# A change to a kernel

A Trainium2 kernel in raw Bass. Each change is traced through the code before it is run; then its result is given, and at the end why.

## The inputs

From the reference program:

~~~python
D_MODEL = 1024
BATCH = 1
SEQ = 128
DEPTH = 1
DEC_BATCH = 1
DEC_SEQ = 512
PAST_LEN = 128
GRID_W = 64
CONV_WIDTH = D_MODEL // 2
DN_HEADS = 4
DN_DK = (D_MODEL // 2) // DN_HEADS
DN_DV = (D_MODEL // 2) // DN_HEADS
DN_KEY = DN_HEADS * DN_DK
DN_VAL = DN_HEADS * DN_DV
CHUNK = 64
D_FF = 2816
N_MOD = 9
EPS = 1e-6
PROJ_DIM = 3 * CONV_WIDTH + 2 * DN_KEY + 2 * DN_VAL + 4 * DN_HEADS
SPLITS = [CONV_WIDTH, 2 * CONV_WIDTH, 3 * CONV_WIDTH,
          3 * CONV_WIDTH + 2 * DN_KEY + DN_VAL,
          3 * CONV_WIDTH + 2 * DN_KEY + 2 * DN_VAL]
kernel_name = "hybrid_conv_gdn_macaron_diffusion_step"
_drawn_inputs = setup_inputs
def setup_inputs(seed: int = 0) -> dict:
    key = jax.random.key(seed)
    ks = jax.random.split(key, 24)
    nrm = lambda k, shape, s: jax.random.normal(k, shape, jnp.float32) * s
    gain = lambda k, shape: 1.0 + 0.02 * jax.random.normal(k, shape, jnp.float32)
    dt = jnp.exp(jax.random.uniform(ks[15], (DEPTH, 2, DN_HEADS), jnp.float32,
                                    np.log(1e-3), np.log(1e-1)))
    return {
        "x_prompt": nrm(ks[0], (BATCH, SEQ, D_MODEL), 1.0),
        "x_sample": nrm(ks[1], (DEC_BATCH, DEC_SEQ, D_MODEL), 1.0),
        "state_dn_fwd": nrm(ks[2], (DEC_BATCH, DEPTH, DN_HEADS, DN_DK, DN_DV), 1.0),
        "state_dn_bwd": nrm(ks[3], (DEC_BATCH, DEPTH, DN_HEADS, DN_DK, DN_DV), 1.0),
        "c": nrm(ks[4], (DEC_BATCH, D_MODEL), 1.0),
        "c_ctx": nrm(ks[5], (D_MODEL,), 1.0),
        "w_ada": nrm(ks[6], (DEPTH, D_MODEL, N_MOD * D_MODEL), 0.5 * D_MODEL ** -0.5),
        "b_ada": nrm(ks[7], (DEPTH, N_MOD * D_MODEL), 0.02),
        "norm_ffn1": gain(ks[8], (DEPTH, D_MODEL)),
        "w_ffn1_in": nrm(ks[9], (DEPTH, D_MODEL, 2 * D_FF), D_MODEL ** -0.5),
        "w_ffn1_out": nrm(ks[10], (DEPTH, D_FF, D_MODEL), D_FF ** -0.5),
        "norm_mix": gain(ks[11], (DEPTH, D_MODEL)),
        "w_mix_in": nrm(ks[12], (DEPTH, D_MODEL, PROJ_DIM), D_MODEL ** -0.5),
        "conv_w": nrm(ks[13], (DEPTH, 3, CONV_WIDTH), 3 ** -0.5),
        "dn_conv_w": nrm(ks[14], (DEPTH, 3, 2 * DN_KEY + DN_VAL), 3 ** -0.5),
        "dn_a_log": jnp.log(jax.random.uniform(ks[16], (DEPTH, 2, DN_HEADS), jnp.float32, 1.0, 16.0)),
        "dn_dt_bias": dt + jnp.log(-jnp.expm1(-dt)),
        "dn_norm": gain(ks[17], (DEPTH, DN_DV)),
        "w_mix_out": nrm(ks[18], (DEPTH, CONV_WIDTH + DN_VAL, D_MODEL), (CONV_WIDTH + DN_VAL) ** -0.5),
        "norm_ffn2": gain(ks[19], (DEPTH, D_MODEL)),
        "w_ffn2_in": nrm(ks[20], (DEPTH, D_MODEL, 2 * D_FF), D_MODEL ** -0.5),
        "w_ffn2_out": nrm(ks[21], (DEPTH, D_FF, D_MODEL), D_FF ** -0.5),
        "norm_final": gain(ks[22], (D_MODEL,)),
    }
def setup_inputs(seed=0):
    import zlib
    import numpy as np
    out = dict(_drawn_inputs(seed))
    spreads = {}
    factors = {'state_dn_bwd': 2.887,
     'norm_ffn1': 8.0,
     'dn_norm': 64.0,
     'norm_ffn2': 21.738,
     'norm_final': 7.935}
    for name, (base, spread) in spreads.items():
        noise = np.random.default_rng([zlib.crc32(name.encode()), seed]).standard_normal(out[name].shape)
        drawn = base * np.exp(spread * noise) if base else spread * noise
        out[name] = __import__('jax').numpy.asarray(drawn.astype(out[name].dtype))
    for name, factor in factors.items():
        out[name] = (out[name] * factor).astype(out[name].dtype)
    return out
~~~

## The kernel

This version passes the check below. Parts that the changes do not touch are left out, as marked.

~~~python
from contextlib import ExitStack
import numpy as np
import concourse.bass as bass
from concourse import mybir
F32 = mybir.dt.float32
F32R = mybir.dt.float32r
BF16 = mybir.dt.bfloat16
ALU = mybir.AluOpType
ACT = mybir.ActivationFunctionType
P = 128
D = 1024
KD = D // P
TP, TS = 128, 512
T = TP + TS
TH = T // 2
NC = T // P
FF = 2816
KF = FF // P
# ... lines 19 to 45 left out
OW = 512
NH = 8
NPL = KF - 2 * NH
OB = ((0, 4, 5, 6, 7), (1, 2, 3, 0, 4))
BX, BY, BZ, BW = (4, 5), (0, 1), (6, 7), (2, 3)
def p_four(k, j):
    return 4 * k + j
def p_left(k, j):
    return 4 * NH + 3 * k + j
def p_right(k, j):
    return 7 * NH + NPL + 2 * k + j
def p_plain(c, r):
    return (7 + 2 * c) * NH + NPL * c + r
# ... lines 59 to 108 left out
def hybrid_layer(nc, x_prompt, x_sample, state_f, state_b, c, c_ctx, w_ada, b_ada, norm1, w1i, w1o, norm_mix,
# ... lines 110 to 112 left out
    with ctx:
        sem = lambda name: ctx.enter_context(nc.semaphore(name))
        place = {"at": 16512}
        def sb(name, shape, dt, at=None):
            size = int(np.prod(shape[1:])) * (2 if dt == BF16 else 4)
            if at is None:
                at = place["at"]
                place["at"] += (size + 31) // 32 * 32
            return nc.alloc_sbuf_tensor_at(name, shape, dt, offset=at)
        x = sb("x", [P, KD, T], F32)
        at_h = place["at"]
        h_hi = sb("h_hi", [P, KD, T + 2], F32R)
        h_lo = sb("h_lo", [P, KD, T + 2], F32R)
        at_g = place["at"]
        place["at"] += 2 * 4 * KF * T
        at_wraw = place["at"]
        w_raw = sb("w_raw", [P, 2, KD * P], F32)
        at_whi = place["at"]
# ... lines 131 to 153 left out
        KB = 1024
# ... lines 155 to 174 left out
        B = 4 * T
# ... lines 176 to 214 left out
        sub = {name: sb("sub_" + name, [P, BS, BS], F32, at=at_g + 32 * B + 1024 * i)
               for i, name in enumerate(("u", "n", "x", "xt", "tmp", "mask"))}
        xx = sb("sub_xx", [P, 2, BS, BS], F32, at=at_ssq)
        neg2, tmp2 = (sb(n, [P, 2, BS, BS], F32, at=at_wraw + 2048 * i) for i, n in enumerate(("sub_n2", "sub_tmp2")))
# ... lines 219 to 224 left out
        spots = [at_g + 40 * B + 2048 * i for i in range(4)] + [at_h + 2048 * i for i in range(18)] + \
# ... lines 226 to 257 left out
        w3_hi = sb("w3_hi", [P, KD * P], F32R, at=at_h + 6 * 4 * (T + 2) + 16)
        w3_lo = sb("w3_lo", [P, KD * P], F32R, at=at_h + 4 * (KD + 6) * (T + 2) + 16)
# ... lines 260 to 263 left out
        yo_lo = sb("yo_lo", [P, 4, T], F32R, at=at_g + 28 * B)
        U1 = [sb(f"U1{a}", [P, OW], F32, at=at_h + 2 * KB * a) for a in range(2)]
        U3 = [sb(f"U3{a}", [P, OW], F32, at=at_h + 4 * KB + 2 * KB * a) for a in range(2)]
        yo = sb("yo", [P, NC, D], F32, at=at_h + 12 * KB)
        gb = sb("gb", [P, 2, D], F32, at=at_h + 32 * KB)
        assert 40 * KB <= 2 * 4 * KD * (T + 2)
# ... lines 270 to 276 stand in the diff
        at_x = 16512
        xs = sb("xs", [P, NH, OW], F32, at=at_x)
        xs_lo = sb("xs_lo", [P, NH, OW], F32R, at=at_x)
        gp_hi = sb("gp_hi", [P, NPL, T], F32R, at=at_x)
        at_far = at_g + KF * B
        gs_hi = sb("gs_hi", [P, NH, 4, 2 * P], F32R, at=at_far)
        s4_at = (at_x + 16 * KB, at_far + 32 * KB)
        s4 = [sb(f"s4_{i}", [P, 4, 2 * P], F32, at=at) for i, at in enumerate(s4_at)]
# ... lines 285 to 292 stand in the diff
        g2_lo = sb("g2_lo", [P, KF, T], F32R, at=at_g)
        g2_hi = sb("g2_hi", [P, KF, T], F32R, at=at_g + GB)
        hf = sb("hf", [P, KD, T], F32, at=at_g + 14 * B)
        xn = [sb(f"xn{i}", [P, T], F32, at=at_g + (12 + i) * B) for i in range(2)]
        xb = sb("xb", [P, KD, T], F32, at=at_g + 14 * B)
        d_xb = nc.dram_tensor("d_xb", [KD, P, T], F32).ap()
        d_gate = nc.dram_tensor("d_gate", [2, D], F32).ap()
        d_ws = nc.dram_tensor("d_ws", [4, NH, P, OW], F32).ap()
# ... lines 301 to 304 left out
        V = [{n: twin(f"{n}_{f}", [P, 4, TH], at_g + GB + 2 * VB * i, VB) for i, n in enumerate(names)}
             for f, names in enumerate((("T2", "T1", "T3", "T4"), ("T2", "T3", "T1", "T4")))]
        B11, B21, B22 = (twin(n, [P, 4, TH], at_h + 2 * VB * i, VB) for i, n in enumerate(("B11", "B21", "B22")))
        w_more = sb("w_more", [P, 2, KD * P], F32, at=at_h + 6 * VB)
        w_first = [sb(f"w_first{f}", [P, 2, KD * P], F32, at=at_g + NP[f] * B) for f in range(2)]
        assert 6 * VB + 8 * KD * P <= 2 * 4 * KD * (T + 2)
        at_ring = at_g + GB + 8 * VB
        S2, S3, S1 = (twin(n, [P, HW4], at_ring + 8 * HW4 * i, 4 * HW4) for i, n in enumerate(("S2", "S3", "S1")))
        S4f = sb("S4f", [P, HW4], F32, at=at_ring + 24 * HW4)
        assert 24 * HW4 + 4 * HW4 <= 2 * GB - GB - 8 * VB
        A11, A22 = (twin(n, [P, HW4], at_whi + 8 * HW4 * i, 4 * HW4) for i, n in enumerate(("A11", "A22")))
        A12, S4 = (twin(n, [P, HW4], at_wlo + 8 * HW4 * i, 4 * HW4) for i, n in enumerate(("A12", "S4")))
# ... lines 317 to 348 left out
        sum_rdy, oh_rdy, op_rdy, pr_done = sem("sum_rdy"), sem("oh_rdy"), sem("op_rdy"), sem("pr_done")
# ... lines 350 to 378 left out
        in_sel, st_sel, SEL_ST = pair("in_sel"), sem("st_sel"), 16 * 8
        st_lt, in_lt = sem("st_lt"), sem("in_lt")
        st_qk, in_ke, in_qk = (pair(n) for n in ("st_qk", "in_ke", "in_qk"))
        kg_rdy, qg_rdy, w_mm, wt_rdy, v_mm, vn_rdy, o_mm, o_read, s_mm, s_rdy = (pair(n) for n in (
            "kg_rdy", "qg_rdy", "w_mm", "wt_rdy", "v_mm", "vn_rdy", "o_mm", "o_read", "s_mm", "s_rdy"))
        osq_rdy, oq_rdy, osum, ort_rdy, orr_rdy, oz_rdy, ob_mm, on_rdy, yh_rdy, yl_rdy = (sem(n) for n in (
            "osq_rdy", "oq_rdy", "osum", "ort_rdy", "orr_rdy", "oz_rdy", "ob_mm", "on_rdy", "yh_rdy", "yl_rdy"))
# ... lines 386 to 392 stand in the diff
        ws_in, WS_IN = (in_sum, sem("ws_in")), 16 * 4 * NH
        nf_in, NF_IN = in_id, 16
        inverted, second_done = ((lambda t, i=i: (r_rdy, 6 + 2 * t + i + 1)) for i in range(2))
# ... lines 396 to 398 left out
        g_made = lambda f, i: (gp_rdy, i + (KF * f + 1))
        g_before = lambda f, s: g_made(f, s + (NP[f] - 1 - S0[f]))
        n_rdy, tsum = (lambda f, k: (vsum, 12 * f + k + 1)), (lambda f, n: (vsum, 12 * f + KD + n + 1))
        hf_rdy, th_rdy = (lambda f, k: (vhi, 17 * f + k + 1)), (lambda f, i: (vhi, 17 * f + KD + i + 1))
        tl_rdy = lambda f, i: (vlo, 7 * f + i + 1)
        SA0 = (0, NP[0])
        summed = lambda n: (cp_rdy, 2 * (n // KD) + 2) if n % KD == 0 else (ac_rdy, 14 * (n // KD) + 2 * (n % KD))
# ... lines 406 to 418 stand in the diff
                          view(d_xb[0, 0, P * t + 32 * b:], [[T, 32], [32 * T, D // 32], [1, 32]])).then_inc(in_rows, 16)
        PIECES = ((0, 0, TP, 0, 0), (0, TP, TH, 1, TP), (1, 0, TH, 1, TH))
        def strip_col(n):
# ... lines 422 to 451 left out
        def _(sp):
# ... lines 453 to 465 left out
            def load_half(n, j, col):
                if n >= ADA:
                    sp.wait_ge(ada_mm, n - ADA + 1)
                sp.dma_start(ada_w[:, n % ADA, :].rearrange("p (k f) -> p k f", k=2),
                             ada_v[:, 2 * j:2 * j + 2, col:col + D]).then_inc(ada_in[n % ADA], 16)
# ... lines 471 to 473 left out
            def load_columns(n):
                if n > 1:
                    sp.wait_ge(*summed(n - 2))
                sp.dma_start(raw_at(n)[:, :], ada_v[:, n % KD, (4 + n // KD) * D:(5 + n // KD) * D]
# ... lines 478 to 480 left out
            for j in range(2):
                load_quarter(j, j, D)
            for u in range(2):
                load_w(u, u, w_in_v[0][:, :, u * FF:u * FF + P], KD, wait=False)
            for j in range(2):
                load_quarter(2 + j, j, D + 512)
# ... lines 487 to 492 left out
            for half in range(2):
                for k in range(4):
                    load_ada(8 + 4 * half + k, k, 4 * half + k, 2 * D, 2 * D)
                    if k == 1:
                        for n in ((0, 1), (3,))[half]:
                            load_columns(n)
                load_in(half + 2)
                for n in ((2,), (4, 5, 6))[half]:
# ... lines 501 to 503 left out
            def load_out_columns(u0, src):
                for q in range(3 * KD):
                    k0, k1 = KO[q % 3]
                    load_w(u0 + q, q % 2, src[:, k0:k1, P * (q // 3):P * (q // 3) + P], k1 - k0)
                    if q == 2:
                        sp.wait_ge(op_rdy, 7 * SE[0])
                        sp.wait_ge(pr_done, 7 * SE[0])
# ... lines 511 to 515 left out
            def load_out_rows():
# ... lines 517 to 519 left out
                for n in range(R_ALL):
                    if n == 4:
                        sp.wait_ge(pr_done, LAST + 5)
                    if n == 6:
                        sp.wait_ge(*c12_rdy(SE[1] - 1))
                    if n >= 8:
# ... lines 526 to 532 stand in the diff
                        for j in range(2):
                            sp.dma_start(gb[:, j, :], d_gate[j:j + 1, :].to_broadcast([P, D])).then_inc(in_rows, 16)
                    if n >= 12 and n % 2 == 0 and (n - 12) // 2 < 4 * NC:
                        turned_rows(sp, (n - 12) // 2)
                    if n == p_right(3, 1):
                        sp.dma_start(nf_b[:, :], norm_f.rearrange("(a f) -> a f", a=1).to_broadcast([P, D])
# ... lines 539 to 588 left out
            def prep_store(g):
                i, d = divmod(g, 2)
                n = step(PREPARED[i], d)
                if d == 1 and i % 2 == 0:
                    for e in range(0 if i else 1, 2):
                        sp.wait_ge(ls_rdy, i + e if i else 1)
                        sp.dma_start(lt_view(step(PREPARED[i], e) if e == 0 else NC - PREPARED[i] if i else 0),
                                     LTp[e][:, :, :]).then_inc(st_lt, 16)
# ... lines 597 to 602 left out
            def pack(b):
                if b == 1:
                    sp.wait_ge(u_read, 1)
                sp.wait_ge(st_lt, 16 * (3, NC, NC)[b])
# ... lines 607 to 618 left out
            def load_sel(n):
# ... lines 620 to 622 left out
                for half in range(2):
                    sp.dma_start(sel[:, n % 2, 2 * half:2 * half + 2, :].rearrange("p a (h c) -> p (a h) c", c=BS),
                                 view(d_sel[n // 2, (2 * half * HEADS * chunks_of(n // 2) + n % 2) * P * BS:],
                                      [[BS, P], [chunks_of(n // 2) * P * BS, 2 * HEADS], [1, BS]])
                                 ).then_inc(in_sel[n % 2], 16)
            def load_lt(n):
                if n > 0:
                    sp.wait_ge(*nt_rdy(n - 1, 2))
                sp.wait_ge(st_lt, 16 * NC)
                sp.dma_start(LT[:, :, :], lt_view(n)).then_inc(in_lt, 16)
# ... lines 633 to 687 left out
            def load_ke(n, d):
# ... lines 689 to 691 left out
                sp.dma_start(ke[d][:, :, :], view(d_ke[n, d], [[CW, P], [1, CW]])).then_inc(in_ke[d], 16)
            def load_o(n, d):
# ... lines 694 to 696 left out
                sp.dma_start(QK[d][:, :, :], view(d_qk[n, d], [[CW, P], [1, CW]])).then_inc(in_qk[d], 16)
                if n > 0:
                    sp.dma_start(qg[d][:, :, :], view(d_qg[n, d], [[CW, P], [1, CW]])).then_inc(in_qk[d], 16)
# ... lines 700 to 746 left out
        def _(pe):
            def unit(u, slot, kt, hi, lo, a_slot, start=True, stop=True, k0=0, h_wait=None, wide=True,
# ... lines 749 to 751 left out
                for k in range(kt):
                    if h_wait is not None:
                        pe.wait_ge(*h_wait(k))
                    wh = w_hi[:, slot, k * P:k * P + P]
                    wl = w_lo[:, slot, k * P:k * P + P]
# ... lines 757 to 849 left out
            def first_pair():
                def tile(k, b, units=(0, 1)):
                    for s in units:
                        wh, wl = (w[:, s, k * P:k * P + P] for w in (w_hi, w_lo))
# ... lines 854 to 856 left out
                def first(k, units=(0, 1)):
# ... lines 858 to 888 left out
                for s in range(2):
                    for k in range(4, KD):
                        tile(k, 1, (s,))
                    for k in range(2):
                        wh, wl = (w[:, s, k * P:k * P + P] for w in (w_hi, w_lo))
# ... lines 894 to 912 left out
            def product(s, p, to, w, v, again=False):
                pe.wait_ge(op_rdy, 7 * s + (p + 1))
                for k in range(4):
                    wh, wl = (t[:, k * P:k * P + P] for t in w[0:2])
# ... lines 917 to 919 left out
                last.then_inc(pr_done, 1)
            def seven(f, s, q):
                X, Y, Z, W = xyzw[q]
                T1, T2, T3, T4 = (V[f][n] for n in ("T1", "T2", "T3", "T4"))
                first = isinstance(s, int) and s == S0[f]
                early = isinstance(s, int) and s < S0[f] + 2
                if early:
                    acc_wait(A_OUT[f] // 2 - 2 + (1 if first else 2), 0)
                    pe.wait_ge(*tl_rdy(f, 4 if first else 6))
# ... lines 929 to 934 left out
                if early:
                    acc_wait(A_OUT[f] // 2 - 2 + (1 if first else 2), 1)
# ... lines 937 to 1124 left out
            def w_product(n, d, s_in):
                pe.wait_ge(in_ke[d], 16 * n)
# ... lines 1127 to 1147 left out
            def o_product(n, d, half):
                s_in = s_of(n, d)
                pe.wait_ge(vn_rdy[d], n + 1)
                pe.wait_ge(in_qk[d], 16 * (2 * n + 1))
# ... lines 1152 to 1229 left out
            def pair_tile(k, wait=None, units=(0, 1)):
# ... lines 1231 to 1233 left out
                for s in units:
                    wh, wl = (w[:, s, k * P:k * P + P] for w in (w_hi, w_lo))
                    for n, (w, m) in enumerate(((wh, hi), (wh, lo), (wl, hi))):
# ... lines 1237 to 1241 left out
            def mix_out(j):
                s = 2 if j == 2 else j % 2
                pe.wait_ge(lo_ready, U_MO + j + 1)
                for k in range(KD):
                    hi, lo = (yc_hi, yc_lo) if k < 4 else (yo_hi, yo_lo)
                    wh, wl = (w[:, k * P:k * P + P] for w in ((w3_hi, w3_lo) if j == 2 else (w_hi[:, s], w_lo[:, s])))
                    for n, (w, m) in enumerate(((wh, hi), (wh, lo), (wl, hi))):
# ... lines 1249 to 1278 left out
            unit(U_F2I + 2, 0, KD, h_hi, h_lo, 2)
            acc_wait(A_F2I // 2 + 1, 1)
            unit(U_F2I + 3, 1, KD, h_hi, h_lo, 1)
            for i in range(2, NP[1]):
# ... lines 1283 to 1289 stand in the diff
                return last
            def block_rows(k, i, a, low):
                at = slice(P * a, P * a + P)
                return gs_hi[:, k, i, at], low[:, at]
            def first_tile(k, half):
                return gs_hi[:, k, 3, P * half:P * half + P], g2_lo[:, k + NH * half, 0:P]
            def four(k):
                lows = (g2_lo[:, k, P:3 * P], xs_lo[:, k, 2 * P:4 * P], g2_lo[:, k, 3 * P:5 * P], xs_lo[:, k, 0:2 * P])
                for j, (i, banks) in enumerate(((0, BX), (3, BY), (1, BZ), (2, BW))):
                    p = p_four(k, j)
# ... lines 1300 to 1307 left out
            def left(k):
                p = p_left(k, 0)
# ... lines 1310 to 1327 left out
            def right(k):
                p = p_right(k, 0)
# ... lines 1330 to 1334 left out
                if k % 4 == 0:
                    pe.wait_ge(*rows_of(4 * NH + NPL + k // 4))
# ... lines 1337 to 1340 left out
            def plain(c, t, r, **more):
                at = slice(P * t, P * t + P)
                return stripe(p_plain(c, r), more.pop("bank", OB[c][t]), gp_hi[:, r, at], g2_lo[:, 2 * NH + r, at], **more)
            for ready in (c11_rdy, u2_rdy, c21_rdy, c12_rdy):
                pe.wait_ge(*ready(SE[1] - 2))
# ... lines 1346 to 1349 left out
            for r in range(NPL):
                pe.wait_ge(*lo_of(p_plain(0, r)))
                pe.wait_ge(*rows_of(4 * NH + r))
                for t in range(NC):
                    last = plain(0, t, r, stop=r == NPL - 1)
                    if r == NPL - 1 and t < NC - 1:
# ... lines 1356 to 1359 left out
            for r in range(2):
                pe.wait_ge(*lo_of(p_plain(1, r)))
# ... lines 1362 to 1366 left out
            for r in (2, 3):
                pe.wait_ge(*lo_of(p_plain(1, r)))
                for t in range(2):
                    plain(1, t, r)
            pe.wait_ge(*lo_of(p_plain(1, NPL - 1)))
            for t in range(NC - 1):
                for r in range(4 if t < 2 else 2, NPL):
# ... lines 1374 to 1376 left out
            for part in range(2):
                for r in range(2, NPL):
                    last = plain(1, NC - 1, r, bank=6 + part, start=r == 2, stop=r == NPL - 1,
                                 f0=OW // 2 * part, f1=OW // 2 * part + OW // 2)
                last.then_inc(oc_done, 1)
        @block.scalar
        def _(act):
# ... lines 1384 to 1407 left out
            nc.scalar.activation(vec[:, :], ps[0][:, 0:NROWS], ACT.Copy).then_inc(vec_rdy, 1)
            nc.scalar.activation(bada[:, :], ps[0][:, P:P + 9 * KD], ACT.Copy).then_inc(vec_rdy, 1)
# ... lines 1410 to 1420 left out
            def ada_out(n, width, dst=ada_r):
# ... lines 1422 to 1424 left out
                nc.scalar.activation(dst[:, 0:width], adap[:, 0:width], ACT.Copy).then_inc(ada_row, 1)
# ... lines 1426 to 1429 left out
            def spread_out(m):
                act.wait_ge(sum_mm, 2 * m + 1)
                nc.scalar.activation(rinv[:, 0:4 * P], ps[4][:, :], ACT.Copy)
                nc.scalar.activation(rinv[:, 4 * P:T], ps[5][:, 0:P], ACT.Copy).then_inc(r_rdy, 1)
# ... lines 1434 to 1445 left out
            nc.scalar.activation(rms[:, :], rms[:, :], ACT.Sqrt, bias=eps[:, :], scale=1.0 / D).then_inc(rt_rdy, 1)
# ... lines 1447 to 1474 left out
            def part_hi(f, i, v, src):
                if i < 4:
                    act.wait_ge(*tsum(f, i))
                nc.scalar.activation(v[0][:, :, :], src, ACT.Copy).then_inc(vhi, 1)
# ... lines 1479 to 1493 left out
            def operand_hi(s, p, w, src):
                nc.scalar.activation(w[0][:, :], src, ACT.Copy).then_inc(oh_rdy, 1)
# ... lines 1496 to 1511 left out
            def seven(f, s, q, prep=True, before_c11=lambda: None):
                X, Y, Z, W = xyzw[q]
                first = isinstance(s, int) and s == S0[f]
                if not first:
                    act.wait_ge(*c12_rdy(s - 1))
                    nc.scalar.activation(c12, c12, ACT.Silu).then_inc(act_ev, 1)
                act.wait_ge(pr_done, 7 * s + 1)
                if not first:
                    act.wait_ge(*u2_rdy(s - 1))
                nc.scalar.activation(p1, X, ACT.Copy).then_inc(act_ev, 1)
                hi_last(f, s, q, ((mm_done, U_OUT[f]),) * 2 if first else ((pr_done, 7 * s - 1), (pr_done, 7 * s)))
                if first:
                    part_hi(f, 5, B21, hf[:, 4:KD, 0:TH])
                    part_hi(f, 6, B22, hf[:, 4:KD, TH:T])
                    for i in range(2):
                        act.wait_ge(*tl_rdy(f, 4))
                        nc.scalar.activation(B11[i][:, :, :], b11_g[i][:, :, :].bitcast(F32), ACT.Copy).then_inc(vhi, 1)
                if prep:
                    hi_a11(f, s + 1, 1 - q, (pr_done, 7 * s + 1))
                before_c11()
                act.wait_ge(pr_done, 7 * s + 5)
                act.wait_ge(*g_before(f, s))
                nc.scalar.activation(c11, X, ACT.Silu).then_inc(act_ev, 1)
                if prep:
                    hi_four(f, s + 1, 1 - q, (pr_done, 7 * s + 5))
            def halve_hi(f, k):
                last = 7 * (SE[f] - 1)
                act.wait_ge(pr_done, last + (6 if k >= 12 else ((2, 4, 3), (2, 3, 4))[f][k // 4]))
                if k >= 20:
                    act.wait_ge(op_rdy, 7 * SE[f])
                act.wait_ge(*g_made(f, k))
                nc.scalar.activation(g2_hi[:, k, :], g32[:, k, :], ACT.Copy).then_inc(gh_rdy, 1)
# ... lines 1544 to 1579 stand in the diff
                out_hi(0)
# ... lines 1581 to 1588 stand in the diff
                tail(f)
                hi_a11(f, S0[f], 0, (mm_done, U_OUT[f] - 1))
                gate_in(NP[f] - 1, A_IN[f], SA0[f])
                hi_four(f, S0[f], 0, (mm_done, U_OUT[f] - 1))
# ... lines 1593 to 1600 left out
                def out_early():
                    act.wait_ge(pr_done, 7 * SE[f] - 6)
# ... lines 1603 to 1608 left out
                act.wait_ge(pr_done, 7 * SE[f] - 1)
# ... lines 1610 to 1616 left out
                for k in range(17, KF):
                    halve_hi(f, k)
            def column_first(c):
# ... lines 1620 to 1622 left out
                elif c < 3:
                    act.wait_ge(pr_done, 7 * SE[0])
# ... lines 1625 to 1627 left out
                for i in range(2):
                    nc.scalar.activation(acc_of(c)[:, i, :], raw_at(KD * c)[:, :], ACT.Copy, scale=silu_c[:, 0, i:i + 1]
# ... lines 1630 to 1677 left out
            def tok(t):
                act.wait_ge(tok_tr, 2 * t + 1)
                if t == 0:
                    act.wait_ge(st_lt, 16 * NC)
                    for d in range(2):
                        act.wait_ge(st_qk[d], 16 * (3 * NC - 2))
                nc.scalar.activation(ktok[:, t, :], ps[4 if t < 2 else 1][:, :], ACT.Copy).then_inc(tok_evA, 1)
            def x_out(n, m):
# ... lines 1686 to 1688 left out
                nc.scalar.activation(flat(Xm), ps[6 if n == 0 and m < 2 else 3][:, :], ACT.Copy).then_inc(xm_rdy, 1)
            def t_out(n, m):
                act.wait_ge(tt_mm, 2 * n + m + 1)
                nc.scalar.activation(flat(Tm), ps[0][:, :], ACT.Copy).then_inc(t_rdy, 1)
# ... lines 1693 to 1703 left out
            for n in range(28):
# ... lines 1705 to 1723 left out
                if n == 9:
                    act.wait_ge(k_mm, 1)
                    nc.scalar.activation(krow[:, :], ps[4][0:NC * HEADS, 0:P], ACT.Copy).then_inc(st_rdy, 1)
                if n == GATE0 + 6:
                    act.wait_ge(gsum, 2)
                    nc.scalar.activation(grow[:, :], ps[6][0:2 * NC * HEADS, 0:P], ACT.Copy).then_inc(act_g, 1)
# ... lines 1730 to 1792 left out
            def w_out(n):
                act.wait_ge(rc_rdy, 2 * n + 2)
                for d in range(2):
# ... lines 1796 to 1798 left out
                    nc.scalar.activation(flat(W[d])[p0:p0 + 64], flat(rc_of(n, 1))[p0:p0 + 64], ACT.Copy).then_inc(wc_rdy, 1)
            def o_out(n, d):
                act.wait_ge(o_mm[1 if n == 0 else d], n + 1)
                nc.scalar.activation(ot[:, :, chunk(n, d) * P:chunk(n, d) * P + P], ps[4 * d + 2][:, :].rearrange(
                    "p (h j) -> p h j", h=HEADS), ACT.Copy).then_inc(o_read[d], 1)
            def first_state(d):
                act.wait_ge(s_mm[d], 1)
                nc.scalar.activation(flat(Sb[d]), ps[4 * d + 1][:, :], ACT.Copy).then_inc(s_rdy[d], 1)
# ... lines 1807 to 1812 left out
            for n in range(-1, NC):
# ... lines 1814 to 1847 left out
                if n in (1, 2):
                    act.wait_ge(y_rdy, 4)
                    for k in (2 * n - 2, 2 * n - 1):
                        nc.scalar.activation(yc_hi[:, k, :], yc[:, k, :], ACT.Copy).then_inc(yh_rdy, 1)
                if n == 0:
# ... lines 1853 to 1855 left out
                    for d, out in enumerate((s_out_f, s_out_b)):
                        act.wait_ge(s_rdy[d], 1)
                        act.dma_start(out[0, 0].rearrange("h k v -> k h v"), Sb[d][:, :, :]).then_inc(out_done, 16)
            for i, (d, seen) in enumerate(((0, NC - 1), (1, NC - 2), (0, NC), (1, NC - 1))):
# ... lines 1860 to 1864 left out
            nc.scalar.activation(w3_hi[:, :], w_raw[:, 0, :], ACT.Copy).then_inc(hi_ready, 1)
# ... lines 1866 to 1869 left out
            for i in range(NC):
                c0 = ODONE[i]
                act.wait_ge(on_rdy, i + 1)
                nc.scalar.activation(yo_hi[:, :, c0 * P:c0 * P + P], ot[:, :, c0 * P:c0 * P + P], ACT.Copy
# ... lines 1874 to 1899 left out
            def row_sum(c, t):
# ... lines 1901 to 1904 left out
                nc.scalar.activation((sa, pn)[n % 2][:, 0:OW], yo[:, t, OW * c:OW * c + OW], ACT.Square,
                                     accum_out=rs[:, n:n + 1]).then_inc(sq_rdy, 1)
            def half_sum(i):
# ... lines 1908 to 1910 left out
                at = OW + OW // 2 * i
                nc.scalar.activation((sa, pn)[n % 2][:, 0:OW // 2], yo[:, NC - 1, at:at + OW // 2], ACT.Square,
                                     accum_out=rs[:, n:n + 1]).then_inc(sq_rdy, 1)
            def last_root():
                act.wait_ge(yn_rdy, NC + 2)
                act.wait_ge(sq_rdy, NC + 2 * KD + 2 * NC + 1)
                nc.scalar.activation(rfin[:, NC - 1:], rs[:, 2 * NC:], ACT.Sqrt, bias=rb[:, NC - 1:], scale=1.0 / D
                                     ).then_inc(rt_rdy, 1)
            def row_root(t):
                act.wait_ge(yn_rdy, NC + 1)
                act.wait_ge(sq_rdy, NC + 2 * KD + NC + t + 1)
                nc.scalar.activation(rfin[:, t:t + 1], rs[:, NC + t:NC + t + 1], ACT.Sqrt, bias=rb[:, t:t + 1],
                                     scale=1.0 / D).then_inc(rt_rdy, 1)
            def first_half(t):
                act.wait_ge(*inverted(t))
                act.wait_ge(yn_rdy, t + 1)
# ... lines 1927 to 1969 stand in the diff
                if t > 0:
                    first_half(t - 1)
            half_sum(0)
# ... lines 1973 to 1977 left out
        def _(dve):
# ... lines 1979 to 2069 left out
            def gate_first(f, i):
# ... lines 2071 to 2074 left out
                dve.wait_ge(*g_made(f, i))
            def unit_scaled(f, i, a_slot):
                dve.wait_ge(mm_done, U_IN[f] + i + 1)
                half = a_slot % 2
# ... lines 2079 to 2117 left out
            def seven(f, s, q, prep=True, before_c21=lambda: None):
                X, Y, Z, W = xyzw[q]
                raw = raw_of(f, s, q)
                first = isinstance(s, int) and s == S0[f]
                if not first:
                    dve.wait_ge(pr_done, 7 * s)
# ... lines 2124 to 2126 left out
                if not first:
                    gate_pair(f, s - 1)
                dve.wait_ge(pr_done, 7 * s + 2)
                dve.wait_ge(*p1_rdy(s))
                if first:
# ... lines 2132 to 2136 left out
                dve.wait_ge(pr_done, 7 * s + 3)
                dve.wait_ge(*u2_rdy(s))
                if not first:
                    dve.wait_ge(*c22_rdy(s - 1))
                nc.vector.tensor_tensor(u3, u2, Z, ALU.add).then_inc(dve_ev, 1)
                if first:
                    part_lo(f, 5, B21, block(1, 0))
                operand_lo(s, 6, S4, S4f[:, :])
                dve.wait_ge(pr_done, 7 * s + 4)
# ... lines 2146 to 2148 left out
                if first:
                    part_lo(f, 6, B22, block(1, 1))
                if prep:
                    sums_of(f, s + 1, 1 - q, (pr_done, 7 * s + 4))
# ... lines 2153 to 2155 left out
                dve.wait_ge(pr_done, 7 * s + 6)
# ... lines 2157 to 2160 left out
            def halve_lo(f, k):
                dve.wait_ge(gh_rdy, KF * f + k + 1)
                nc.vector.tensor_tensor(g2_lo[:, k, :], g32[:, k, :], g2_hi[:, k, :].bitcast(F32), ALU.subtract
                                        ).then_inc(g_rdy, 1)
            def g_lo(i):
                dve.wait_ge(gh_rdy, KF + i + 1)
# ... lines 2167 to 2182 left out
                elif i < 4 * NH + NPL:
                    r = i - 4 * NH
                    hi, dst, src = gp_hi[:, r, :], g2_lo[:, 2 * NH + r, :], g32[:, 2 * NH + r, :]
                else:
                    b = i - 4 * NH - NPL
# ... lines 2188 to 2197 stand in the diff
                top, low = slice(2 * step, 2 * step + 2), slice(NH + 2 * step, NH + 2 * step + 2)
                a11, a21, a22 = g32[:, top, P:3 * P], g32[:, top, 3 * P:5 * P], g32[:, low, 3 * P:5 * P]
                s1, s2 = xs[:, top, 0:2 * P], xs[:, top, 2 * P:4 * P]
                made = PS + (4 * step if step < 2 else 8 + 3 * (step - 2))
                if part == 0:
                    dve.wait_ge(*g_made(1, NH + 2 * step + 1))
# ... lines 2204 to 2219 left out
            def rows_start_lo():
                out_lo(1)
                dve.wait_ge(pr_done, 7 * SE[1])
# ... lines 2223 to 2228 left out
            def strassen(f):
# ... lines 2230 to 2282 left out
                def out_early():
                    halve_lo(f, 0)
                    halve_lo(f, 1)
                    dve.wait_ge(pr_done, 7 * SE[f] - 2)
# ... lines 2287 to 2290 left out
                dve.wait_ge(pr_done, 7 * SE[f])
# ... lines 2292 to 2440 left out
            def prepare(i, d):
# ... lines 2442 to 2444 left out
                if i > 0:
                    if d == 0 and i % 2 == 0:
                        dve.wait_ge(st_lt, 16 * (i - 1))
# ... lines 2448 to 2463 left out
            def sub_start(b):
# ... lines 2465 to 2469 left out
                half = P // 2
                nc.vector.tensor_tensor(neg[0:half, :, :], u[0:half, :, :], mask[0:half, :, :], ALU.mult)
                nc.vector.tensor_tensor(neg[half:P, :, :], u[half:P, :, :].rearrange("p a b -> p b a"),
                                        mask[half:P, :, :], ALU.mult).then_inc(u_read, 1)
# ... lines 2474 to 2482 left out
            def both_start():
                dve.wait_ge(pk_in, 64 * 3)
                dve.wait_ge(lo_ready, U_MI + 27)
                mask, half = sub["mask"], P // 2
# ... lines 2487 to 2506 left out
            def tok(t):
                dve.wait_ge(tok_tr, 2 * t + 2)
                if t == 0:
                    dve.wait_ge(st_lt, 16 * NC)
# ... lines 2511 to 2781 left out
            def residual_rows(c, t):
# ... lines 2783 to 2785 left out
                if last:
                    dve.wait_ge(*mm_of(p_plain(c, 1 if c else NPL - 1)))
# ... lines 2788 to 2800 left out
            def fold(a):
                nc.vector.tensor_tensor(U3[a][:, :], U3[a][:, :], gb[:, 1, OW:], ALU.mult).then_inc(pf_rdy, 1)
                dve.wait_ge(pf_rdy, PF + 2 * a + 3)
                nc.vector.tensor_tensor(yo[:, 3 + a, OW:], yo[:, 3 + a, OW:], U3[a][:, :], ALU.add).then_inc(pf_rdy, 1)
            def gained_half(t):
                dve.wait_ge(nf_in, NF_IN + 16)
                dve.wait_ge(sq_rdy, NC + 2 * KD + t + 1)
                nc.vector.tensor_tensor(yo[:, t, 0:OW], yo[:, t, 0:OW], nf_b[:, 0:OW], ALU.mult).then_inc(yn_rdy, 1)
# ... lines 2809 to 2820 left out
            def second_half(t):
                dve.wait_ge(*inverted(t))
                nc.vector.scalar_tensor_tensor(out=yo[:, t, OW:], in0=yo[:, t, OW:], scalar=rfin[:, t:t + 1],
                                               in1=nf_b[:, OW:], op0=ALU.mult, op1=ALU.mult).then_inc(r_rdy, 1)
            def combine(out, a, one, two, op, step, *ready):
                dve.wait_ge(*ready)
# ... lines 2827 to 2874 left out
            for r in range(NPL):
# ... lines 2876 to 2880 left out
                if r == NPL - 1:
                    dve.wait_ge(sq_rdy, NC + 2 * KD + NC)
                    nc.vector.tensor_scalar(rb[:, :], rs[:, 0:NC], 1.0 / D, EPS, ALU.mult, ALU.add).then_inc(yn_rdy, 1)
# ... lines 2884 to 2893 left out
            nc.vector.scalar_tensor_tensor(out=rb[:, NC - 1:], in0=rs[:, 2 * NC - 1:2 * NC], scalar=1.0 / D,
                                           in1=rb[:, NC - 1:], op0=ALU.mult, op1=ALU.add).then_inc(yn_rdy, 1)
# ... lines 2896 to 2899 left out
        def _(pool):
# ... lines 2901 to 2915 left out
            def weight_sums(i):
                ks = (2 * i, 2 * i + 1)
                ready, n = ws_in[i % 2], 16 * 16 * (i // 2)
                def added(j, k, row, c):
                    pool.dma_start(d_ws[j, k], w_out_p[:, row, OW * c:OW * c + OW], accum_op=ALU.add).then_inc(ready, 16)
                for k in ks:
                    for j in (0, 2):
                        pool.dma_start(d_ws[j, k], w_out_p[:, k, OW:D]).then_inc(ready, 16)
                pool.wait_ge(ready, n + 16 * 4)
# ... lines 2925 to 2927 left out
                pool.wait_ge(ready, n + 16 * 8)
                for k in ks:
                    pool.dma_start(d_ws[1, k], d_ws[0, k]).then_inc(ready, 16)
                pool.wait_ge(ready, n + 16 * 10)
                for k in ks:
                    added(1, k, k, 0)
                pool.wait_ge(ready, n + 16 * 12)
                for k in ks:
                    pool.dma_start(d_ws[3, k], d_ws[1, k]).then_inc(ready, 16)
                pool.wait_ge(ready, n + 16 * 14)
                for k in ks:
                    added(3, k, NH + k, 0)
                pool.wait_ge(ready, n + 16 * 16)
            for i in range(NH // 2):
                pool.wait_ge(pr_done, 7 * (4 * i) + 7)
# ... lines 2943 to 2959 left out
            def mask(n, m):
                i = 3 * n + m
                if m == 0:
                    pool.wait_ge(in_lt, 16 * (n + 1))
# ... lines 2964 to 2978 left out
            for n in range(NC):
# ... lines 2980 to 2985 left out
                pool.wait_ge(in_sel[n % 2], 32 * (n // 2 + 1))
# ... lines 2987 to 3041 left out
~~~

## The check

Each version is built for the chip and then run in the instruction-level simulator with its race detector on. The run must end, and the outputs must be finite and agree with the reference within bounds. A version can fail by a data race, a semaphore race, a deadlock, NaN or inf, wrong values, a read of memory that it has not written, or a refusal by the build. The simulator fills memory that was never written with NaN and refuses most reads of bytes that still belong to an earlier tile.

## Change 1, to the kernel above

~~~diff
--- before.py
+++ after.py
@@ -270,7 +270,11 @@
         at_rinv = at_ssq - 2592
         w_raws = [sb(f"w_row{i}", [P, OW], F32, at=at) for i, at in enumerate(
             [at_wraw + 2 * KB * i for i in range(4)] + [at_h + 8 * KB, at_h + 10 * KB, at_rinv, at_rinv + 2 * KB])]
-        ring_hi = [sb(f"ring_hi{i}", [P, OW], F32R, at=at_whi + 2 * KB * i) for i in range(4)]
+        ring_at = [at_whi, at_whi + 4 * KB, at_g + KF * B + 36 * KB, at_g + KF * B + 40 * KB]
+        ring_hi = [sb(f"ring_hi{i}", [P, OW], F32R, at=ring_at[i // 2] + 2 * KB * (i % 2)) for i in range(8)]
+        pair_hi = [sb(f"pair_hi{i}", [P, 2 * OW], F32R, at=at) for i, at in enumerate(ring_at)]
+        pair_raw = [sb(f"pair_raw{i}", [P, 2 * OW], F32, at=at)
+                    for i, at in enumerate((at_wraw, at_wraw + 4 * KB, at_h + 8 * KB, at_rinv))]
         ring_lo = [sb(f"ring_lo{i}", [P, OW], F32R, at=at_wlo + 2 * KB * i) for i in range(4)]
         rs, rb, rfin = (sb(n, [P, w], F32, at=at_rinv + 4 * KB + 64 * i)
                         for i, (n, w) in enumerate((("rs", 2 * NC + 1), ("rb", NC), ("rfin", NC))))
@@ -285,8 +289,8 @@
         s4_lo = [sb(f"s4_lo{i}", [P, 4, 2 * P], F32R, at=at) for i, at in enumerate(s4_at)]
         t2_at = lambda k: at_far + KF * B - 2 * KB * (k + 1)
         moved = [sb(f"moved{i}", [P, OW], F32, at=t2_at(i)) for i in range(2)]
-        nf_b = sb("nf_b", [P, D], F32, at=t2_at(7))
-        assert s4_at[1] + 4 * KB <= t2_at(7) and 4 * NPL * T <= 16 * KB
+        nf_b = sb("nf_b", [P, D], F32, at=t2_at(3))
+        assert s4_at[1] + 4 * KB <= ring_at[2] and ring_at[3] + 4 * KB <= t2_at(3) and 4 * NPL * T <= 16 * KB
         HW4 = 4 * P
         GB = KF * B
         g32 = sb("g32", [P, KF, T], F32, at=at_g)
@@ -386,7 +390,7 @@
         xt_rdy, st_rows, in_rows = (sem(n) for n in ("xt_rdy", "st_rows", "in_rows"))
         oc_done, yn_rdy, y_lo, out_done = (sem(n) for n in ("oc_done", "yn_rdy", "y_lo", "out_done"))
         out_read, out_added = ((lambda n, i=i: (x_upd, 2 * KD + 2 * n + i + 1)) for i in range(2))
-        fr_in, FR_IN = in_ke + in_qk + in_sel + [in_lt, st_lt], (64, 64, 144, 144, 96, 64, 80, 80)
+        fr_in, FR_IN = in_ke + in_qk, (64, 64, 144, 144)
         (fo_mm, FO_MM), (fo_hi, FO_HI), (fo_rdy, FO_RDY) = (x_mm, 15), (xm_rdy, 15), (t_rdy, 10)
         (fp_rdy, FP), (fe_rdy, FE), (pf_rdy, PF), (ps_rdy, PS) = (
             (re_rdy, 10), (rc_rdy, 10), (eq_rdy, 10), (e_rdy, 10))
@@ -406,13 +410,11 @@
         SUMS_AT = tuple((j, b) for j in range(1, 7) for b, m in enumerate((2, 2, 1) if j == 6 else (1, 1 if j in (2, 5) else 2, 2)) for _ in range(m))
         slot_of = {n: SUMS_AT[7 * (n // KD - 1) + max(n % KD - 1, 0) - (1 if n % KD == 0 and n > KD else 0)]
                    for n in range(KD, 5 * KD)}
-        raw_in = lambda n: (fr_in[n % 8], FR_IN[n % 8] + 16 * (n // 8) + 16)
+        raw_in = lambda q: (fr_in[q % 4], FR_IN[q % 4] + 32 * (q // 4) + 32)
         lo_of, mm_of = (lambda p: (fo_rdy, FO_RDY + p + 1)), (lambda p: (fo_mm, FO_MM + p + 1))
         rows_of = lambda i: (g_rdy, KF + i + 1)
         s_made = lambda k: (ps_rdy, PS + (4 * (k // 2) + 3 if k < 4 else 8 + 3 * (k // 2 - 2) + 3))
         LAST = 7 * (SE[1] - 1)
-        def operand(p):
-            return w_raws[p % 8], raw_in(p)
         def turned_rows(eng, i):
             t, b = divmod(i, 4)
             eng.dma_start(yo[32 * b:32 * b + 32, t, :].rearrange("p (c j) -> p c j", j=32),
@@ -526,7 +528,7 @@
                         sp.wait_ge(*lo_of(n - 8))
                     row, c, made = w_block(n)
                     src = w_out_v[1][:, row, OW * c:OW * c + OW] if made is None else d_ws[made, row]
-                    sp.dma_start(w_raws[n % 8][:, :], src).then_inc(fr_in[n % 8], 16)
+                    sp.dma_start(w_raws[n % 8][:, :], src).then_inc(fr_in[n // 2 % 4], 16)
                     if n == 10:
                         sp.wait_ge(pr_done, 7 * SE[1])
                         sp.wait_ge(op_rdy, 7 * SE[1])
@@ -1283,7 +1285,7 @@
                 swiglu_in(i, U_F2I, A_F2I)
             strassen(1)
             def stripe(p, bank, gh, gl, start=False, stop=False, f0=0, f1=OW):
-                wh, wl = (w[p % 4][:, f0:f1] for w in (ring_hi, ring_lo))
+                wh, wl = ring_hi[p % 8][:, f0:f1], ring_lo[p % 4][:, f0:f1]
                 for n, (g, w) in enumerate(((gh, wh), (gl, wh), (gh, wl))):
                     last = pe.matmul(ps[bank][:, 0:f1 - f0], g, w, start=start and n == 0, stop=stop and n == 2,
                                      skip_group_check=True)
@@ -1544,36 +1546,37 @@
             def g_hi(i):
                 if i < 2 * NH:
                     k = i // 2
-                    act.wait_ge(pr_done, LAST + (2, 2, 3, 3, 3, 4, 4, 6)[k])
-                    act.wait_ge(*s_made(k))
+                    if i % 2 == 0:
+                        act.wait_ge(pr_done, LAST + (2, 2, 3, 3, 3, 4, 4, 6)[k])
+                        act.wait_ge(*s_made(k))
                     dst = gs_hi[:, k, 2 * (i % 2):2 * (i % 2) + 2, :].rearrange("p a t -> p (a t)")
                     src = g32[:, k, P:5 * P] if i % 2 == 0 else xs[:, k, :]
                 elif i < 4 * NH:
                     k = i // 2 - NH
-                    act.wait_ge(*mm_of(p_four(k, 3)))
                     if i % 2 == 0:
+                        act.wait_ge(*mm_of(p_four(k, 3)))
                         dst, src = gs_hi[:, k, 0:2, :].rearrange("p a t -> p (a t)"), g32[:, NH + k, P:5 * P]
                     else:
                         dst = gs_hi[:, k, 3, :].rearrange("p (a t) -> p a t", a=2)
                         src = g32[:, k:k + NH + 1:NH, 0:P]
                 elif i < 4 * NH + NPL:
                     r = i - 4 * NH
-                    act.wait_ge(*mm_of(p_four(NH - 1, 3)))
-                    act.wait_ge(*g_made(1, 2 * NH + r))
+                    if r == 0:
+                        act.wait_ge(*mm_of(p_four(NH - 1, 3)))
+                        act.wait_ge(*g_made(1, KF - 1))
                     dst, src = gp_hi[:, r, :], g32[:, 2 * NH + r, :]
                 else:
                     b = i - 4 * NH - NPL
                     act.wait_ge(ps_rdy, PS + (8 if b == 0 else 15))
                     dst, src = gs_hi[:, 4 * b:4 * b + 4, 2, :], s4[b][:, :, :]
                 nc.scalar.activation(dst, src, ACT.Copy).then_inc(gh_rdy, 1)
-            def out_hi(p):
-                src, ready = operand(p)
-                act.wait_ge(*ready)
-                if p > 3:
-                    act.wait_ge(*mm_of(p - 4))
+            def out_hi(q):
+                act.wait_ge(*raw_in(q))
+                if q > 3:
+                    act.wait_ge(*mm_of(2 * q - 7))
                 else:
-                    act.wait_ge(pr_done, LAST + (1, 1, 6, 6)[p])
-                nc.scalar.activation(ring_hi[p % 4][:, :], src[:, :], ACT.Copy).then_inc(fo_hi, 1)
+                    act.wait_ge(pr_done, LAST + (1, 6, 6, 6)[q])
+                nc.scalar.activation(pair_hi[q % 4][:, :], pair_raw[q % 4][:, :], ACT.Copy).then_inc(fo_hi, 1)
             def rows_early_hi():
                 g_hi(0)
                 g_hi(1)
@@ -1581,8 +1584,7 @@
                 g_hi(2)
                 g_hi(3)
             def rows_start_hi():
-                for p in (1, 2, 3):
-                    out_hi(p)
+                out_hi(1)
                 act.wait_ge(*c12_rdy(SE[1] - 1))
                 nc.scalar.activation(c12, c12, ACT.Silu).then_inc(act_ev, 1)
             def strassen(f):
@@ -1927,43 +1929,37 @@
                 nc.scalar.activation(yo[:, t, 0:OW], yo[:, t, 0:OW], ACT.Copy, scale=rfin[:, t:t + 1]).then_inc(y_lo, 1)
             nc.scalar.activation(rfin[:, 0:1], eps[:, :], ACT.Sqrt)
             for k in range(NH - 1):
-                p = p_four(k + 1, 0)
-                out_hi(p)
-                out_hi(p + 1)
+                out_hi(2 * k + 2)
                 if k < NH - 2:
                     g_hi(2 * k + 4)
-                out_hi(p + 2)
-                if k < NH - 2:
                     g_hi(2 * k + 5)
-                out_hi(p + 3)
+                out_hi(2 * k + 3)
             for i in range(4):
                 g_hi(2 * NH + i)
             for a in range(2):
                 act.wait_ge(*mm_of(p_four(NH - 1, 0)))
                 nc.scalar.activation(U1[a][:, :], ps[BX[a]][:, :], ACT.Copy).then_inc(fp_rdy, 1)
-            for j in range(3):
-                out_hi(p_left(0, j))
-            for k in range(1, NH):
-                out_hi(p_left(k, 0))
-                if k < NH - 1:
-                    g_hi(2 * NH + 2 * k + 2)
-                out_hi(p_left(k, 1))
-                if k < NH - 1:
-                    g_hi(2 * NH + 2 * k + 3)
-                out_hi(p_left(k, 2))
-            for r in range(NPL):
+            first = p_left(0, 0) // 2
+            out_hi(first)
+            out_hi(first + 1)
+            g_hi(2 * NH + 4)
+            g_hi(2 * NH + 5)
+            for m in range(2 * NH - 6):
+                g_hi(2 * NH + 6 + m)
+                out_hi(first + 2 + m)
+            for r in range(0, NPL, 2):
                 g_hi(4 * NH + r)
-                out_hi(p_plain(0, r))
+                g_hi(4 * NH + r + 1)
+                out_hi(p_plain(0, r) // 2)
             for b in range(2):
-                out_hi(p_right(0, b))
+                out_hi(p_right(b, 0) // 2)
                 g_hi(4 * NH + NPL + b)
-            for k in range(1, NH):
-                for j in range(2):
-                    out_hi(p_right(k, j))
+            for k in range(2, NH):
+                out_hi(p_right(k, 0) // 2)
                 if k > 2 and k - 3 < NC:
                     row_sum(0, k - 3)
-            for r in range(NPL):
-                out_hi(p_plain(1, r))
+            for r in range(0, NPL, 2):
+                out_hi(p_plain(1, r) // 2)
             for t in range(NC - 1):
                 row_sum(1, t)
                 row_root(t)
@@ -2188,10 +2184,12 @@
                     hi, dst, src = gs_hi[:, 4 * b:4 * b + 4, 2, :], s4_lo[b][:, :, :], s4[b][:, :, :]
                 nc.vector.tensor_tensor(dst, src, hi.bitcast(F32), ALU.subtract).then_inc(g_rdy, 1)
             def out_lo(p):
-                dve.wait_ge(fo_hi, FO_HI + p + 1)
+                dve.wait_ge(fo_hi, FO_HI + p // 2 + 1)
                 if p < 4:
                     dve.wait_ge(pr_done, LAST + (5, 5, 7, 7)[p])
-                nc.vector.tensor_tensor(ring_lo[p % 4][:, :], operand(p)[0][:, :], ring_hi[p % 4][:, :].bitcast(F32),
+                else:
+                    dve.wait_ge(*mm_of(p - 4))
+                nc.vector.tensor_tensor(ring_lo[p % 4][:, :], w_raws[p % 8][:, :], ring_hi[p % 8][:, :].bitcast(F32),
                                         ALU.subtract).then_inc(fo_rdy, 1)
             def s_sums(i):
                 step, part = divmod(i, 2)
~~~

### Trace

1. Hunks in order.
- a. `ring_hi` grows to 8 slots over four areas `ring_at`; new aliases `pair_hi` (F32R) and `pair_raw` (F32), each [P, 1024].
- b. `nf_b` moves from `t2_at(7)` to `t2_at(3)`; new assert.
- c. `fr_in` shrinks to four semaphores, `in_ke + in_qk`, bases (64, 64, 144, 144).
- d. `raw_in(q)` counts pairs by 32; `operand` is removed.
- e. Load n increments `fr_in[n // 2 % 4]`.
- f. `stripe` reads `ring_hi[p % 8]`, `ring_lo[p % 4]`.
- g. `g_hi` drops waits for odd i and r > 0; `out_hi(q)` copies a pair and waits on `mm_of(2q - 7)`.
- h. `rows_start_hi` issues `out_hi(1)` only.
- i. The ACT order is rewritten in pairs.
- j. `out_lo` waits on `fo_hi` by pair and gains `mm_of(p - 4)`.

2. Numbers. KF = 22, NPL = 6, B = 2560, GB = 56320. p_four covers 0..31, p_left 32..55, p_plain(0) 56..61, p_right 62 + 2k + j = 62..77, p_plain(1) = 72 + 6 + r = 78..83. That is 84 blocks, 42 pairs, and every section starts at an even p.

3. Addresses. `at_far` = `at_g` + GB. `s4_at[1]` + 4 KB = far + 36864 = `ring_at[2]`. `ring_at[3]` + 4 KB = far + 45056. `t2_at(3)` = far + 56320 − 8192 = far + 48128. The assert holds. `nf_b` ends at far + 52224 = `t2_at(1)`, so it touches neither `moved` tile. `pair_raw[i]` covers `w_raws[2i]` and `w_raws[2i+1]` exactly: wraw + 0/2K, +4K/6K, h + 8K/10K, rinv + 0/2K. `pair_hi[i]` covers `ring_hi[2i]` and `ring_hi[2i+1]`. The copy is F32 SBUF to F32R SBUF on ScalarE, 4096 bytes per partition, legal. `pair_raw` bytes are written under the name `w_raws`, and `ring_hi` bytes under `pair_hi`. These are fixed-address raw tensors and each read byte has a writer.

4. Semaphore `fr_in`. Two DMAs now share one semaphore per round; can `raw_in(q)` be met by another load? Slot 0: loads 0, 1 give 64 + 32 = 96 = `raw_in(0)`. Load 8 waits `lo_of(0)`, which needs `fo_hi` ≥ FO_HI + 1, which comes after ACT passed `raw_in(0)`. For q = 21, slot 1: 64 + 160 + 32 = 256 from loads 42, 43; load 50 waits `lo_of(42)`, after `out_hi(21)`. For q = 41: 64 + 320 + 32 = 416, the final value. Each wait is the full sum of what can be in flight. Bases: `in_ke` 4 × 16 = 64 and `in_qk` 16 × 9 = 144 agree with the passing constants. Closed by `lo_of(n - 8)`.

5. Overwrite of raw slots. Load n + 8 waits `lo_of(n)`; `out_lo(n)` read `w_raws[n % 8]` and waited for the completed pair copy. Both readers are finished.

6. Deadlock at the start? `out_hi(0)` now needs load 1, which has no gate (n < 4). `out_hi(1)` needs loads 2, 3, also ungated. `out_hi(2)` needs `pr_done` LAST + 5. `out_hi(3)` needs `c12_rdy(SE[1] - 1)`, which `rows_start_hi` waits on earlier. Steady state: `out_hi(q)` needs load 2q + 1, hence `lo_of(2q - 7)`, from pair q − 4, and `mm_of(2q - 7)`. `out_lo(p)` needs `mm_of(p - 4)`. All point backwards. `mm_of(p)` for `four` and `left` is incremented in omitted lines under the same numbering as before.

7. First write into the old slots. q = 0 writes `at_whi` 0..4 KB (A11 hi and lo) after LAST + 1; q = 1 writes A22 after LAST + 6. These are the former (1, 1, 6, 6) values.

8. First write into the new slots. What lived at far + 36 KB .. 44 KB? `V` lies at `at_g + GB + 2*VB*i`. VB is defined in omitted lines; a [P, 4, 320] four-byte half is 5120 bytes, so 8·VB = 40960 and `at_ring` = far + 40960. The printed assert gives 14336 ≤ 15360, consistent.
- `pair_hi[2]`, far + 36864..40960, lies in V's i = 3 twin, T4 for f = 1 (hi 30720..35840, lo 35840..40960), in its lo half.
- `pair_hi[3]`, far + 40960..45056, is S2 hi and lo.
Both are PE operands of the Strassen products. `out_hi(2)` and `out_hi(3)` print a wait of `pr_done` LAST + 6 only, while the last product is LAST + 7 = 7·SE[1]. Which product reads T4 and S2?

9. Product order from printed lines. DVE calls `operand_lo(s, 6, S4, ...)`, so index 6 uses S4 as weight and `product` waits `op_rdy` 7s + p + 1. Step 7 shows A11 is free at +1 and A22 at +6. `out_lo` shows A12 free at +5 and S4 at +7. So A22 is read by the product giving +6, S4 by +7. In the Winograd scheme A22 pairs with T4, A12 with B21, S4 with B22, S2 with T2. On that pairing T4 is last read at +6 and S2 at one of +2..+4. The passing `g_hi` waits (2, 2, 3, 3, 3, 4, 4, 6)[k] agree: `gs_hi[:, k]` is 4096 bytes each, k = 7 spans 28672..32768 and reaches T4 hi at 30720, and its wait is +6. T2 (0..10240, k = 0, 1) is free at +2, so S2 is too. The product list itself is omitted, but LAST + 6 covers both areas. Later reuse of these bytes: `s4[1]` ends at 36864 and `nf_b` has moved out.

10. `nf_b` at far + 48128 is loaded at n = p_right(3, 1) = 69, after `lo_of(61)`, long after S3/S1 were last read. No overlap with the ring remains.

11. Dropped `g_hi` waits. Odd i < 16 follows even i with the same k on ACT in every call order: (0,1), (2,3), (2k+4, 2k+5) for k = 0..5, reaching 15. Likewise 16..19, 20, 21, then 22..31 in order. The waits are identical per k. For r > 0, `mm_of(31)` was waited at r = 0, and `g_made(1, 21)` implies 16..21 on the one counter. The `gh_rdy` order 32..37, 38, 39 is unchanged.

12. ACT order against PE. Four section: pairs 2..15. Left: 16, 17, then m = 0..9 gives 18..27. `out_hi(18)` needs `mm_of(29)`; `out_hi(27)` needs `mm_of(47)` = left(5, 0), whose g rows k = 5 (i = 26, 27) were issued at m = 4, 5. `g_hi(31)` waits nothing; `g_hi(30)` waits `mm_of(31)`. A middle trip, m = 4: `out_hi(22)` needs `mm_of(37)` = left(1), rows 18, 19 issued earlier. Plain: 28..30. Right: b = 0, 1 gives 31, 32; `out_hi(32)` needs `mm_of(57)`; k = 2..7 gives 33..38, `row_sum(0, 0..4)` for k = 3..7 as before. Then 39..41. `fo_hi` counts q + 1 in order. DVE's interleaving of `g_lo` and `out_lo` is omitted. ACT runs further ahead, but `g_hi(38)` now follows p = 63 as well as 62: `out_hi(31)` needs load 63, `lo_of(55)`, `mm_of(55)`, all before the plain section. No cycle shows.

13. `ring_lo` and `ring_hi` reuse. The removed `mm_of(p - 4)` on ACT guarded `ring_lo` indirectly; it now stands in `out_lo`. `pair_hi[q % 4]` was last read by PE at p = 2q − 8, 2q − 7, covered by `mm_of(2q - 7)`, and by DVE `out_lo(2q - 7)`, covered through load 2q + 1 waiting `lo_of(2q - 7)`. PE reads hi after `lo_of(p)`, which follows the copy.

14. Weighing. No count, address or wait fails on the printed lines. The riskiest access is the first write of `pair_hi[2]` over T4 lo, closed by `act.wait_ge(pr_done, LAST + (1, 6, 6, 6)[q])`. A lesser risk is a cycle through the omitted DVE order. A pass is forecast.

Verdict before the run: it passes the check (chance of passing: 80 in 100).

### Result

The version read memory that it had not written, or went out of bounds.

~~~text
RuntimeError: Attempt to read data for sbuf tensor pair_raw0_213 (id: 170) accessed memory that's potentially conflicting with
  - w_row0_193 (line 121, 
~~~

## Trying a fix

The message, cut after `line 121`, is about a read of `pair_raw0_213` (id 170); the conflicting tensor is `w_row0_193`, and line 121 is the allocation in `sb`. SP's load 0 writes `w_raws[0]` at `at_wraw`; `out_hi(0)` then reads `pair_raw[0]` there, a second allocation covering that row and the next. The bytes belong to the tensor that wrote them, so arrival on time does not help. The change's `pair_raw` definition set this off; step 3's claim that any writer suffices is wrong. `ring_hi` repeats the slip: ACT writes `pair_hi`, PE and DVE read `ring_hi`. A repair must give writer and reader one tensor while keeping the pair copy. Slicing both row lists from the pair tensors does so at every use; splitting the copy would undo the change.

~~~diff
--- before.py
+++ after.py
@@ -269,11 +269,9 @@
         assert 40 * KB <= 2 * 4 * KD * (T + 2)
         at_rinv = at_ssq - 2592
-        w_raws = [sb(f"w_row{i}", [P, OW], F32, at=at) for i, at in enumerate(
-            [at_wraw + 2 * KB * i for i in range(4)] + [at_h + 8 * KB, at_h + 10 * KB, at_rinv, at_rinv + 2 * KB])]
         ring_at = [at_whi, at_whi + 4 * KB, at_g + KF * B + 36 * KB, at_g + KF * B + 40 * KB]
-        ring_hi = [sb(f"ring_hi{i}", [P, OW], F32R, at=ring_at[i // 2] + 2 * KB * (i % 2)) for i in range(8)]
         pair_hi = [sb(f"pair_hi{i}", [P, 2 * OW], F32R, at=at) for i, at in enumerate(ring_at)]
         pair_raw = [sb(f"pair_raw{i}", [P, 2 * OW], F32, at=at)
                     for i, at in enumerate((at_wraw, at_wraw + 4 * KB, at_h + 8 * KB, at_rinv))]
+        ring_hi, w_raws = ([t[i // 2][:, OW * (i % 2):OW * (i % 2) + OW] for i in range(8)] for t in (pair_hi, pair_raw))
         ring_lo = [sb(f"ring_lo{i}", [P, OW], F32R, at=at_wlo + 2 * KB * i) for i in range(4)]
         rs, rb, rfin = (sb(n, [P, w], F32, at=at_rinv + 4 * KB + 64 * i)
~~~

The loads, the pair copy, `out_lo` and `stripe` now name the same tensors through slices at unchanged addresses, so both ownership conflicts go. Slices of slices already occur in `mix_out`, and no count or wait moves. The risks are a left-out use of `w_raws` or `ring_hi` that needs a tensor, or a second fault the early stop hid, likely in the new areas over T4 and S2 or in the left-out DVE order. A pass is likelier than not. Chance of passing: 77 in 100.

The patched version passed the check.

The run confirms that one tensor per buffer ends the refusal; the patched version was not run on a chip. Addresses, copies and waits are those of the failing version, so the patch quiets the check over a program that does the same, and it gives up no part of the change. That `ring_hi` alone would have been refused is not shown, since both lists were mended together.

## Why change 1 failed

The deciding rule is the check's own: the simulator "refuses most reads of bytes that still belong to an earlier tile". Before the change, `out_hi` took its source from `operand`, which returned `w_raws[p % 8]`, the same tensor that the load writes, and `ring_hi` was both written and read under its own name. By the code only the checker objects: the bytes read are the loaded ones, ordered by `raw_in(q)`.

The trace in hindsight. Step 3 found the place and closed it wrongly: "These are fixed-address raw tensors and each read byte has a writer." It assumed, without support, that a writer under any name satisfies the simulator. In the diff `pair_raw` has its own `sb(f"pair_raw{i}", ...)` call and is used as the source in `out_hi`, with no printed line that writes it; that could be read before the run. Step 14 then ranked the write of `pair_hi[2]` as riskiest and left both aliases out, so its pass forecast was false. The address sums in step 3 and the counts in step 4 (96, 256, 416) recount correctly. The patched version leaves `ring_at`, `raw_in` and the LAST + 6 wait unchanged.

To carry over. When a change adds a second allocation over existing SBUF bytes, check for each read, under the old name or the new, that all of its bytes were last written under that same name, since the simulator refuses most reads otherwise. Slices of one tensor give both views under one name.
